# A change to a kernel

A Trainium2 kernel in raw Bass. Each change is traced through the code before it is run; then its result is given, and at the end why.

## The inputs

From the reference program:

~~~python
D_MODEL = 1024
BATCH = 1
SEQ = 256
DEPTH = 2
GRID_W = 64
CTX_LEN = 256
Q_BLOCK = 128
ROPE_THETA = 10000.0
NORM_EPS = 1e-6
GQA_HEADS = 6
GQA_KV_HEADS = 2
GQA_GROUP = GQA_HEADS // GQA_KV_HEADS
HEAD_DIM = 64
MLA_HEADS = 6
MLA_NOPE = 64
MLA_ROPE = 32
MLA_QK = MLA_NOPE + MLA_ROPE
MLA_V = 64
MLA_Q_RANK = 256
MLA_KV_RANK = 128
POOL_WINDOWS = (2, 4, 8, 16)
POOL_GROUPS = len(POOL_WINDOWS)
POOL_GROUP_DIM = 64
POOL_WIDTH = POOL_GROUPS * POOL_GROUP_DIM
MIX_WIDTH = GQA_HEADS * HEAD_DIM + MLA_HEADS * MLA_V + POOL_WIDTH
IN_SIZES = (GQA_HEADS * HEAD_DIM, GQA_KV_HEADS * HEAD_DIM, GQA_KV_HEADS * HEAD_DIM,
            MLA_Q_RANK, MLA_KV_RANK, MLA_ROPE, POOL_WIDTH)
IN_WIDTH = sum(IN_SIZES)
D_FF = 4 * D_MODEL
N_MOD = 6
A_HEADS = 8
A_HEAD_DIM = 64
A_V_DIM = 2 * A_HEAD_DIM
A_WIDTH = A_HEADS * A_V_DIM
B_HEADS = 8
B_QK_DIM = 64
B_V_DIM = 128
B_WIDTH = B_HEADS * B_V_DIM
CONV_WIDTH = 4
CHUNK = 64
EPS = 1e-6
NEG_INIT = -1e30
D_IN = sum(SPLITS)
def setup_inputs(seed=0):
    out = dict(first_inputs(seed))
    for name, value in second_inputs(seed + 1).items():
        if name != "x":
            out[name + "_2"] = value
    return out
def setup_inputs(seed=0):
    import zlib
    import numpy as np
    out = dict(_drawn_inputs(seed))
    spreads = {}
    factors = {'g_q_gqa': 8.0,
     'g_k_gqa': 8.0,
     'g_cq': 8.0,
     'g_ckv': 6.669,
     'g_q_mla': 8.0,
     'g_k_mla': 8.0,
     'ls_pool': 2.789,
     'norm_g_2': 4.148,
     'q_norm_g_2': 8.0,
     'k_norm_g_2': 8.0,
     'lambda_qk_2': 2.895,
     'attn_norm_g_2': 8.0,
     'conv_b_2': 7.731,
     'igate_b_2': 64.0,
     'mlstm_norm_g_2': 8.0}
    for name, (base, spread) in spreads.items():
        noise = np.random.default_rng([zlib.crc32(name.encode()), seed]).standard_normal(out[name].shape)
        drawn = base * np.exp(spread * noise) if base else spread * noise
        out[name] = __import__('jax').numpy.asarray(drawn.astype(out[name].dtype))
    for name, factor in factors.items():
        out[name] = (out[name] * factor).astype(out[name].dtype)
    return out
~~~

## The kernel

This version passes the check below. Parts that the changes do not touch are left out, as marked.

~~~python
import math
from contextlib import ExitStack
import numpy as np
import concourse.bass as bass
from concourse import mybir
F32 = mybir.dt.float32
F32R = mybir.dt.float32r
BF16 = mybir.dt.bfloat16
I32 = mybir.dt.int32
ALU = mybir.AluOpType
ACT = mybir.ActivationFunctionType
AX_X = mybir.AxisListType.X
P = 128
D = 1024
KC = D // P
SEQ = 256
CTX = 256
TOK = CTX + SEQ
LAT = CTX
DEPTH = 2
# ... lines 21 to 23 left out
GQ, GK, HD = 6, 2, 64
MH, MNOPE, MROPE, MV = 6, 64, 32, 64
# ... lines 26 to 32 left out
NH2 = 8
TAPS = 4
# ... lines 35 to 37 left out
RING = 3
SQ = 3
SLOT = 512
SIN_LIMIT = 3.1415925
MS_LAG = 2
# ... lines 43 to 47 left out
BLOCKS = FF // D
# ... lines 49 to 51 left out
RB = {"g": 0, "gq": 8, "gk": 9, "ga": 10, "gm": 11, "cb": 12, "cw": 20, "ib": 52, "fb": 53, "lam": 54}
# ... lines 53 to 70 left out
        for s, half in blocks:
# ... lines 72 to 106 left out
        part = math.floor(left / bits) * bits
# ... lines 108 to 127 left out
    use, count = {}, [0] * 8
    def take(key, bank):
        use[key] = (bank, count[bank])
# ... lines 131 to 138 left out
        for name, kind, banks in units:
# ... lines 140 to 161 left out
        pair = 0
# ... lines 163 to 214 left out
def mlp_slots(i):
    order = []
# ... lines 217 to 222 stand in the diff
        for m in range(4):
# ... lines 224 to 229 stand in the diff
        if i == 0:
# ... lines 231 to 235 left out
        for j, key in enumerate(mlp_slots(i)):
# ... lines 237 to 239 left out
    for l in range(DEPTH):
# ... lines 241 to 244 left out
        for name in ("ga", "gb", "outa", "outb", "wo"):
            slots += [(name, l, n) for n in range(2)]
# ... lines 247 to 264 stand in the diff
    slot_no = {k: n for n, k in enumerate(slots)}
# ... lines 266 to 271 left out
    with ExitStack() as ctx:
# ... lines 273 to 279 left out
        def rounded_view(name, shape):
            return nc.alloc_sbuf_tensor_at(name + "_r", shape, F32R, offset=place[name])
        def sem(name):
            return ctx.enter_context(nc.semaphore(name))
        ps = ctx.enter_context(nc.psum_tensor("ps", [P, 8, 512], F32))
        filled = [sem(f"bank{b}_filled") for b in range(8)]
        drained = [sem(f"bank{b}_drained") for b in range(8)]
        cst = sb("cst", [P, NCONST])
        xT = sb("xT", [P, KC, TOK])
        hT = sb("hT", [P, KC, TOK])
        ring = sb("ring", [P, RING, KC, SLOT])
# ... lines 291 to 294 left out
        w_if = sb("w_if", [P, DEPTH, KC, 16])
# ... lines 296 to 303 left out
        rstd = sb("rstd", [P, 2, 512])
        nt = sb("nt", [P, 2, 512])
        rs = sb("rs", [P, 2, SEQ])
        pb = sb("pb", [P, 3, 512])
        pT = sb("pT", [P, 2, 4, SEQ])
# ... lines 309 to 319 left out
        def region(n, pat=None, **kw):
            v = big[:, at[0]:at[0] + n]
            at[0] += n
            return v.rearrange(pat, **kw) if pat else v
        hT_r = rounded_view("hT", [P, KC, TOK])
        big_r = rounded_view("big", [P, 16384])
        h_hi, h_lo = hT_r, big_r[:, 2 * KC * TOK:3 * KC * TOK].rearrange("p (k t) -> p k t", k=KC)
        hid_hi, hid_lo = (big_r[:, j * KC * TOK:(j + 1) * KC * TOK].rearrange("p (k t) -> p k t", k=KC) for j in range(2))
        gran = big_r[:, 3 * KC * TOK:].rearrange("p (b a k c) -> p b a k c", b=2, a=2, k=KC)
# ... lines 329 to 347 left out
        aqT = region(8 * SEQ, "p (c t) -> p c t", c=8)
        akT = region(8 * SEQ, "p (c t) -> p c t", c=8)
        av_tok = region(2 * D, "p (t d) -> p t d", t=2)
        gazT = region(8 * SEQ, "p (c t) -> p c t", c=8)
# ... lines 352 to 362 stand in the diff
        ang = pb[:, 0, :]
# ... lines 364 to 371 left out
        small_landed = sem("small_landed")
# ... lines 373 to 378 stand in the diff
        hid_ready = sem("hid_ready")
# ... lines 380 to 391 left out
        nt_ready = sem("nt_ready")
        h_ready = sem("h_ready")
# ... lines 394 to 404 left out
        th_ready = sem("th_ready")
        th_used = sem("th_used")
        z_ready = sem("z_ready")
# ... lines 408 to 411 left out
        gated = sem("gated")
        ua_ready = sem("ua_ready")
# ... lines 414 to 416 left out
        dve_chain = sem("dve_chain")
# ... lines 418 to 420 left out
        def bank(key):
            return ps[:, use[key][0], :]
        def await_bank(eng, key):
            b, n = use[key]
            eng.wait_ge(filled[b], n + 1)
        def drain(ins, key):
            ins.then_inc(drained[use[key][0]], 1)
        def await_drained(eng, key):
            b, n = use[key]
            eng.wait_ge(drained[b], n + 1)
# ... lines 431 to 434 left out
        def gain(s, row, rows=P):
            return prm[0:rows, s, row:row + 1]
# ... lines 437 to 460 left out
        def roped_before(tag, part):
            fam, i = tag
            per = len(ROPED) + 2 * MH
# ... lines 464 to 471 stand in the diff
                slot_release.append((late_used, 2 * key[2] + 2))
            elif (key, 3) in gran_no:
                slot_release.append((lo_ready, gran_no[(key, 3)] + 1))
# ... lines 475 to 481 stand in the diff
                if fam == "a":
                    order = [((tag, "n1"), KC, None)]
# ... lines 484 to 490 left out
                for key, chunks, applied in order:
# ... lines 492 to 494 left out
                    sq_release.append((filled[use[key][0]], use[key][1] + 1))
                    if applied is not None:
# ... lines 497 to 507 stand in the diff
            sp.dma_start(cst[:, :], A["consts"]).then_inc(const_landed, 16)
            sp.dma_start(x_tok[:, 0:2, :], A["ctx"][0].rearrange("(t p) d -> p t d", p=P)).then_inc(x_landed, 16)
            sp.dma_start(x_tok[:, 2:4, :], A["x"][0].rearrange("(t p) d -> p t d", p=P)).then_inc(x_landed, 16)
            def source(key):
# ... lines 512 to 520 left out
                if name == "down":
                    half, g = divmod(n, BLOCKS)
# ... lines 523 to 565 left out
        def _(pool):
            chain = [0]
            def link(ins):
                chain[0] += 1
                ins.then_inc(pool_chain, 1)
                pool.wait_ge(pool_chain, chain[0])
# ... lines 572 to 629 left out
            for l in range(DEPTH):
                tag = ("b", l)
# ... lines 632 to 640 stand in the diff
            n_sq = [0]
            n_unit = [0]
            def start_bank(key):
                b, n = use[key]
                assert seen[b] == n, (key, b, n, seen[b])
                seen[b] += 1
                if n:
                    pe.wait_ge(drained[b], n)
                return ps[:, b, :]
            def fill(ins, key):
                ins.then_inc(filled[use[key][0]], 1)
            def slot(key):
                n = slot_no[key]
                pe.wait_ge(slot_landed[n % RING], landed_at[n])
                return ring[:, n % RING, :, :]
            mm = nc.tensor.matmul
# ... lines 657 to 730 left out
            def split_product(n, hi, lo, T):
# ... lines 732 to 738 stand in the diff
                    mm(b[:, 0:T], w_hi[:, k, :], hi(k), start=(k == 0), stop=False)
                    mm(b[:, 0:T], w_hi[:, k, :], lo(k), start=False, stop=False)
                    last = mm(b[:, 0:T], w_lo[:, k, :], hi(k), start=False, stop=(k == KC - 1))
                fill(last, key)
            def plain_product(key, w, m, cols, src, T, k_rows=P):
                b = start_bank(key)
                for k in range(KC):
                    last = mm(b[0:cols, 0:T], w[:, k, m:m + cols], src(k), start=(k == 0), stop=(k == KC - 1))
                fill(last, key)
# ... lines 748 to 750 left out
            for i in range(DEPTH):
# ... lines 752 to 882 left out
                h_seen[0] += KC
# ... lines 884 to 890 stand in the diff
                            split_product(n, lambda k: hid_hi[:, k, t0:TOK], lambda k: hid_lo[:, k, t0:TOK], TOK - t0)
                    if i == 0 and 1 <= j <= N_LATE:
                        late_sum(j - 1)
            for l in range(DEPTH):
# ... lines 895 to 898 left out
                fill(mm(b[:, 0:2], cc("ones", HD), small[0:HD, 16:18], start=True, stop=True), key)
# ... lines 900 to 944 stand in the diff
                for q in range(2):
# ... lines 946 to 958 left out
                for s_ in range(U + 5):
# ... lines 960 to 989 left out
                    if 0 <= p < 2 * NH2 and not odd:
# ... lines 991 to 995 left out
                        mm(b[:, 0:SEQ], vt[:, 0, h * P:(h + 1) * P], pT[:, p % 2, 0, :], start=True, stop=False)
                        fill(mm(b[:, P:SEQ], vt[:, 1, h * P:(h + 1) * P], pT[:, p % 2, 1, P:SEQ], start=False,
# ... lines 998 to 1010 stand in the diff
                for g in range(2):
# ... lines 1012 to 1016 left out
        def _(act):
# ... lines 1018 to 1020 left out
            act_fn = nc.scalar.activation
            def link(ins):
                chain[0] += 1
                ins.then_inc(act_chain, 1)
                act.wait_ge(act_chain, chain[0])
# ... lines 1026 to 1053 left out
            nts = [0]
            n_hi = [0]
            n_hid = [0]
            def hi_to(n):
                for g in range(n_hi[0], n):
# ... lines 1059 to 1067 stand in the diff
                for k in range(KC):
                    nts[0] += 1
                    act.wait_ge(nt_ready, nts[0])
# ... lines 1071 to 1073 left out
                    last.then_inc(h_hi_ready, 1)
            def shift(made, count, i, which, s0, t0):
                act.wait_ge(made, count)
                for k in range(KC):
                    nts[0] += 1
                    act.wait_ge(nt_ready, nts[0])
                    for s in range(s0, 2):
                        act_fn(hT[:, k, s * SEQ:(s + 1) * SEQ], nt[:, k % 2, s * SEQ:(s + 1) * SEQ], ACT.Identity,
                               bias=mod[:, i, which + k, s:s + 1]).then_inc(h_ready, 1)
            def run_units(tag, units):
                n = len(units)
                for j in range(n + MS_LAG):
                    if j < n:
                        name, kind, banks = units[j]
                        if kind == "norm":
# ... lines 1089 to 1094 stand in the diff
                            s0 = 0 if i == 0 else 1
                            await_bank(act, (tag, name, 0))
                            act.wait_ge(padded, i + 1)
                            drain(act_fn(upad[:, int(name[1]), s0:2, PAD:PAD + SEQ],
# ... lines 1099 to 1104 left out
                    if j >= MS_LAG and units[j - MS_LAG][1] == "norm":
                        name = units[j - MS_LAG][0]
                        parts, t0, T, dsts, _, _, width, _ = unit_of(tag, name)
                        reciprocal_root((tag, name, "ms"), parts, T, width)
            for i in range(DEPTH):
# ... lines 1110 to 1126 left out
                for s_ in range(len(units) + 2):
                    if s_ < len(units):
                        u = s_
                        h, s, qt = units[u]
                        keys = sets[s][1] * P
# ... lines 1132 to 1138 left out
                    if 0 <= u:
                        h, s, qt = units[u]
                        tiles, pair = sets[s][1], u // 2
                        await_bank(act, (tag, "t", u))
                        if pair >= 2:
                            await_bank(act, (tag, "o", pair - 2))
                        drain(act_fn(pT[:, pair % 2, 0:tiles, qt * P:(qt + 1) * P],
                                     bank((tag, "t", u))[:, 0:tiles * P].rearrange("p (j q) -> p j q", j=tiles),
                                     ACT.Copy), (tag, "t", u))
                for k in range(KC):
# ... lines 1149 to 1162 stand in the diff
                        k = key[2] % KC
                        if n >= 3:
                            act.wait_ge(up_ready, n - 2)
                        f = sq[:, n % SQ, 0:TOK - t0]
                        drain(act_fn(f, bank(key)[:, 0:TOK - t0], ACT.Relu), key)
                        await_drained(act, key)
                        link(act_fn(f, f, ACT.Square))
                        act_fn(hid_hi[:, k, t0:TOK], f, ACT.Copy).then_inc(hid_ready, 1)
            exps = sum(24 * len(sets_of(j)) for j in range(DEPTH))
            for l in range(DEPTH):
                tag = ("b", l)
                nc.scalar.preload_act_table_set("natural_log_exp_and_others")
                await_bank(act, (tag, "lam"))
                drain(act_fn(small[:, 0:2], bank((tag, "lam"))[:, 0:2], ACT.Exp), (tag, "lam"))
# ... lines 1177 to 1192 stand in the diff
                        act.wait_ge(th_used, n - 1)
                    act_fn(th[:, c % 2, :], zt[:, c % 2, :], ACT.Tanh).then_inc(th_ready, 1)
# ... lines 1195 to 1197 left out
                act_fn(gates[0:8, 2, :], gates[0:8, 2, :], ACT.Ln, bias=epsc[0:8, 1:2]).then_inc(gln_ready, 1)
                tokens_copy("bv", mv_tok)
# ... lines 1200 to 1205 stand in the diff
                        await_drained(act, (tag, "az", c - 2))
                    act_fn(th[:, c % 2, :], bank(key)[:, 0:SEQ], ACT.Tanh, scale=0.5).then_inc(th_ready, 1)
# ... lines 1208 to 1216 stand in the diff
                await_bank(act, key)
                link(act_fn(gcol[:, 0:2, :], bank(key)[:, 0:16].rearrange("p (a h) -> p a h", a=2), ACT.Copy))
                drain(act_fn(gcol[:, 2:4, :], bank(key)[:, 16:32].rearrange("p (a h) -> p a h", a=2), ACT.Exp), key)
# ... lines 1220 to 1223 left out
                for s_ in range(U + 6):
                    if s_ < U:
                        u = s_
                        p, i = divmod(u, 2)
                        h, keys = p % NH2, (i + 1) * P
# ... lines 1229 to 1253 left out
                    if 0 <= p < 2 * NH2:
                        if odd:
                            reciprocal_root((tag, "oms", p), P, SEQ, P)
# ... lines 1257 to 1267 stand in the diff
            n_r = [0]
            V = nc.vector
            def link(ins):
                chain[0] += 1
                ins.then_inc(dve_chain, 1)
                dve.wait_ge(dve_chain, chain[0])
# ... lines 1274 to 1335 left out
            def late_partial(j, q):
# ... lines 1337 to 1340 left out
                for k in (2 * q, 2 * q + 1):
                    for s in range(2):
# ... lines 1343 to 1345 left out
                        else:
                            dve.wait_ge(dve_chain, chain[0] if k == KC - 1 and s or k % 2 == 0 else chain[0] - 1)
                            ins = V.scalar_tensor_tensor(acc, w, c, acc, ALU.mult, ALU.add)
# ... lines 1349 to 1365 left out
            hs = [0]
            nts = [0]
            n_lo = [0]
            n_hid = [0]
            h_his = [0]
            def lo_to(n):
# ... lines 1372 to 1379 stand in the diff
                dve.wait_ge(h_hi_ready, h_his[0])
# ... lines 1381 to 1384 left out
                last.then_inc(h_ready, 1)
# ... lines 1386 to 1406 left out
            def apply_norm(tag, name):
                parts, t0, T, dsts, gains, _, width, _ = unit_of(tag, name)
# ... lines 1409 to 1414 left out
            def sine_product(tag, name):
# ... lines 1416 to 1421 left out
                drain(V.tensor_tensor(rs[0:parts, n % 2, :], bank(key)[0:parts, 0:SEQ], sin[0:parts, :], ALU.mult), key)
# ... lines 1423 to 1429 stand in the diff
                        await_bank(dve, (tag, name, 0))
                        drain(V.tensor_copy(v_tok[:, :, :], bank((tag, name, 0))[:, :].rearrange("p (t c) -> p t c", t=4)),
                              (tag, name, 0))
                    elif name == "kr":
                        await_bank(dve, (tag, name, 0))
                        drain(V.tensor_copy(krT[0:MROPE, :], bank((tag, name, 0))[0:MROPE, :]), (tag, name, 0))
# ... lines 1436 to 1450 left out
            for i in range(DEPTH):
# ... lines 1452 to 1463 left out
                for s_ in range(len(units) + 4):
# ... lines 1465 to 1485 left out
                    if 0 <= u and u % 2 == 1:
                        h, s, _ = units[u]
# ... lines 1488 to 1496 left out
                for c in range(2):
# ... lines 1498 to 1500 left out
                    drain(V.tensor_scalar(mixT[:, 6 + c, cols], bank(key)[:, cols], gain(i, RA["ls"] + c), None, ALU.mult),
# ... lines 1502 to 1515 stand in the diff
                        k = key[2] % KC
                        dve.wait_ge(hid_ready, n + 1)
                        V.tensor_tensor(hid_lo[:, k, t0:TOK], sq[:, n % SQ, 0:TOK - t0],
                                        hid_hi[:, k, t0:TOK].bitcast(F32), ALU.subtract).then_inc(up_ready, 1)
# ... lines 1520 to 1528 left out
            for l in range(DEPTH):
                tag = ("b", l)
                s = DEPTH + l
                V.tensor_tensor(small[0:HD, 16:18], prm[0:HD, s, RB["lam"]:RB["lam"] + 4:2],
                                prm[0:HD, s, RB["lam"] + 1:RB["lam"] + 4:2], ALU.mult).then_inc(lam_prod, 1)
# ... lines 1534 to 1554 stand in the diff
                        for j in range(1, TAPS):
                            last = V.scalar_tensor_tensor(z, convb[:, c % 2, j:j + SEQ], tap(j), z, ALU.mult, ALU.add)
                            if j < TAPS - 1:
                                link(last)
                        last.then_inc(z_ready, 1)
# ... lines 1560 to 1573 left out
                V.tensor_tensor(G(2), G(2), G(3), ALU.subtract).then_inc(gabs_ready, 1)
                dve.wait_ge(gln_ready, l + 1)
                link(V.tensor_tensor(G(3), G(3), G(2), ALU.subtract))
                link(V.tensor_tensor_scan(G(7), G(3), G(8), 0.0, ALU.add, ALU.add))
                link(V.tensor_tensor(G(4), G(0), G(7), ALU.subtract))
# ... lines 1579 to 1592 stand in the diff
                                                 ALU.mult), key)
# ... lines 1594 to 1597 left out
                for s_ in range(U + 6):
                    if s_ < U and s_ // 2 < NH2:
                        u = s_
                        i = u % 2
                        keys = (i + 1) * P
# ... lines 1603 to 1632 left out
                    if 0 <= p < 2 * NH2 and odd:
# ... lines 1634 to 1657 stand in the diff
                for g in range(2):
# ... lines 1659 to 1676 left out
~~~

## The check

Each version is built for the chip and then run in the instruction-level simulator with its race detector on. The run must end, and the outputs must be finite and agree with the reference within bounds. A version can fail by a data race, a semaphore race, a deadlock, NaN or inf, wrong values, a read of memory that it has not written, or a refusal by the build. The simulator fills memory that was never written with NaN and refuses most reads of bytes that still belong to an earlier tile. The race detector takes semaphore waits and drains, with what follows from them, as order. Queue order serves between TensorE's matmuls and transposes, except in the row-tile case below; on another engine it does not order a compute instruction's write after an earlier compute instruction's read, whatever the distance. It also counts as data races, when nothing orders them, two engines on one PSUM bank and 32-partition quadrant, reads included; two matmuls from different row tiles of one tiling mode into one bank and quadrant; and two Pool instructions in which different Q7 cores both read or both write the same 16 partitions, the cores being counted from each operand's start partition. A wait on an engine's compute instruction covers its earlier compute instructions. Most reads of SBUF or PSUM bytes last written under another tensor's name are refused, padding included.

## Change 1, to the kernel above

~~~diff
--- before.py
+++ after.py
@@ -217,6 +217,9 @@
     for n in range(BLOCKS):
         order += [("up", i, 2 * n), ("up", i, 2 * n + 1), ("down", i, n), ("down", i, BLOCKS + n)]
     return order
+BEFORE = ("aq", "ak", "av", "bqk", "bv", "az", "bo", "bz")
+AFTER = ("ga", "gb", "outa", "outb", "wo")
+MLP_BUFS, B_BUFS = 2, 3
 def granules_of(i):
     g = []
     for name, _, n in mlp_slots(i):
@@ -224,6 +227,25 @@
             key = (("a", i), "up", 4 * n + m) if name == "up" else (("a", i), "down", n % BLOCKS, n // BLOCKS * 4 + m)
             g.append(((name, i, n), m, key))
     return g
+def granules_b(l):
+    b = ("b", l)
+    before, after = [], []
+    for name in BEFORE[:-2]:
+        for n in range(2):
+            for m in range(4):
+                if name in ("av", "bv"):
+                    product = (b, name, 2 * n + 1) if m == 3 else None
+                elif name in ("aq", "ak"):
+                    product = (b, f"{name}{4 * n + m}", 0)
+                else:
+                    product = (b, name, 4 * n + m)
+                before.append(((name, l, n), m, product))
+    for n in range(2):
+        for m in range(4):
+            before += [((name, l, n), m, (b, name, 4 * n + m)) for name in BEFORE[-2:]]
+    for name in AFTER:
+        after += [((name, l, n), m, (b, name, 4 * n + m)) for n in range(2) for m in range(4)]
+    return before, after
 def plan_slots():
     slots = []
     for i in range(DEPTH):
@@ -247,18 +269,12 @@
     return slots
 def last_product(key):
     name, i, n = key
-    a, b = ("a", i), ("b", i)
+    a = ("a", i)
     if name == "mod":
         return (a, "modrow", n)
     if name == "win":
         return [(a, "k", 0), (a, "v", 0), (a, "p1", 0)][n]
-    if name == "wout":
-        return (a, name, 4 * n + 3)
-    if name in ("aq", "ak"):
-        return (b, f"{name}{4 * n + 3}", 0)
-    if name in ("av", "bv"):
-        return (b, name, 2 * n + 1)
-    return (b, name, 4 * n + 3)
+    return (a, name, 4 * n + 3)
 def program(nc, A, out):
     use = plan_banks()
     slots = plan_slots()
@@ -352,11 +368,23 @@
         mqkT = region(8 * SEQ, "p (c t) -> p c t", c=8)
         mv_tok = region(2 * D, "p (t d) -> p t d", t=2)
         gbzT = region(8 * SEQ, "p (c t) -> p c t", c=8)
-        hbT = region(8 * SEQ, "p (c t) -> p c t", c=8)
-        tgaT, tgbT, uT = aqT, akT, av_tok.rearrange("p t d -> p (t d)").rearrange("p (c t) -> p c t", c=8)
-        oaT = hT[:, :, SEQ:TOK]
+        tgaT, tgbT = aqT, akT
         convb = nt[:, :, 0:SEQ + TAPS - 1]
         zt = rs
+        def over(t):
+            return big_r[:, t * 8 * SEQ:(t + 1) * 8 * SEQ].rearrange("p (c t) -> p c t", c=8)
+        xT_r = rounded_view("xT", [P, KC, TOK])
+        pT_r = rounded_view("pT", [P, 2, KC, P])
+        hb1_hi, hb1_lo = hT_r[:, :, 0:SEQ], xT_r[:, :, 0:SEQ]
+        oa_hi, oa_lo = hT_r[:, :, SEQ:TOK], over(3)
+        ob_hi, ob_lo = over(7), over(6)
+        u_hi, u_lo = over(2), xT_r[:, :, 0:SEQ]
+        def pair(region):
+            v = region.rearrange("p c t -> p (c t)").rearrange("p (a k c) -> p a k c", a=2, k=KC)
+            return v[:, 0], v[:, 1]
+        bufs_before = [(hT_r[:, :, SEQ:SEQ + P], hT_r[:, :, SEQ + P:TOK]), pair(over(7)), (pT_r[:, 0], pT_r[:, 1])]
+        bufs_after = [pair(over(4)), pair(over(5)), (pT_r[:, 0], pT_r[:, 1])]
+        ot = rs
         th = w_ukv[:, 0, 0:2 * SEQ].rearrange("p (a t) -> p a t", a=2)
         gates = w_uq[0:8, :, :, :].rearrange("p a b c -> p (a b c)")[:, 0:9 * SEQ].rearrange("p (a t) -> p a t", a=9)
         y_tok = ring[:, 0, 0:4, :].rearrange("p a b -> p (a b)").rearrange("p (t d) -> p t d", t=2)
@@ -373,6 +401,7 @@
         wpool_zeroed = sem("wpool_zeroed")
         pos_landed = sem("pos_landed")
         slot_landed = [sem(f"slot{r}_landed") for r in range(RING)]
+        gran_used = sem("gran_used")
         hi_ready = sem("hi_ready")
         lo_ready = sem("lo_ready")
         h_hi_ready = sem("h_hi_ready")
@@ -464,8 +493,34 @@
             if fam == "a":
                 return i * per + (len(ROPED) if part else 0)
             return DEPTH * per + 16 * i
-        granules = [g for i in range(DEPTH) for g in granules_of(i)]
+        granules, gran_bufs, gran_before, gran_cap = [], [], [], []
+        first_gran = {}
+        def phase(name, gs, bufs):
+            first_gran[name] = len(granules)
+            for j, g in enumerate(gs):
+                granules.append(g)
+                gran_bufs.append(bufs[j % len(bufs)])
+                gran_before.append(len(granules) - 1 - len(bufs) if j >= len(bufs) else None)
+                gran_cap.append(first_gran[name] + len(gs))
+        for i in range(DEPTH):
+            phase(("mlp", i), granules_of(i), [(gran[:, r, 0], gran[:, r, 1]) for r in range(2)])
+        for l in range(DEPTH):
+            before, after = granules_b(l)
+            phase(("before", l), before, bufs_before)
+            phase(("after", l), after, bufs_after)
         gran_no = {(key, m): n for n, (key, m, _) in enumerate(granules)}
+        gran_of = {product: n for n, (_, _, product) in enumerate(granules) if product}
+        gran_release, n_used = [], 0
+        for _, _, product in granules:
+            if product:
+                b, n = use[product]
+                gran_release.append((filled[b], n + 1))
+            else:
+                n_used += 1
+                gran_release.append((gran_used, n_used))
+        def split_by(key):
+            n = gran_of[key]
+            return min(n + 1 + (MLP_BUFS if key[0][0] == "a" else B_BUFS), gran_cap[n])
         slot_release = []
         for key in slots:
             if key[0] == "mod" and key[1] == 1:
@@ -475,7 +530,7 @@
             else:
                 b, n = use[last_product(key)]
                 slot_release.append((filled[b], n + 1))
-        sq_release, rstd_release, n_used, h_total, nt_total = [], [], 0, 0, 0
+        sq_release, rstd_release, n_used, nt_total = [], [], 0, 0
         for fam in ("a", "b"):
             for i in range(DEPTH):
                 tag = (fam, i)
@@ -497,11 +552,10 @@
                         rstd_release.append((drained[use[applied][0]], use[applied][1] + 1))
                     elif fam == "a":
                         nt_total += KC
-                        h_total += KC * (2 if key[1] == "n1" else 1)
                         rstd_release.append((nt_ready, nt_total))
                     else:
-                        h_total += KC
-                        rstd_release.append((h_ready, h_total))
+                        nt_total += KC
+                        rstd_release.append((nt_ready, nt_total))
         block = ctx.enter_context(nc.Block())
         @block.sync
         def _(sp):
@@ -632,9 +686,19 @@
                 rope_units(tag, units_b(), 0)
                 for p in range(2 * NH2):
                     h = p % NH2
-                    dst, gate = (oaT[:, h, :], gazT[:, h, :]) if p < NH2 else (hbT[:, h, :], gbzT[:, h, :])
+                    gate, hi, lo = (gazT, oa_hi, oa_lo) if p < NH2 else (gbzT, ob_hi, ob_lo)
+                    o = ot[:, p % 2, :]
                     await_drained(pool, (tag, "o", p))
-                    nc.gpsimd.tensor_tensor(dst, dst, gate, ALU.mult).then_inc(gated, 1)
+                    link(nc.gpsimd.tensor_tensor(o, o, gate[:, h, :], ALU.mult))
+                    link(nc.gpsimd.tensor_copy(hi[:, h, :], o))
+                    nc.gpsimd.tensor_tensor(lo[:, h, :], o, hi[:, h, :].bitcast(F32), ALU.subtract).then_inc(gated, 1)
+                for c in range(8):
+                    await_drained(pool, (tag, "outa", c))
+                    await_drained(pool, (tag, "outb", c))
+                    link(nc.gpsimd.tensor_tensor(tgaT[:, c, :], tgaT[:, c, :], zt[:, c % 2, :], ALU.add))
+                    link(nc.gpsimd.tensor_copy(u_hi[:, c, :], tgaT[:, c, :]))
+                    nc.gpsimd.tensor_tensor(u_lo[:, c, :], tgaT[:, c, :], u_hi[:, c, :].bitcast(F32), ALU.subtract)\
+                        .then_inc(ua_ready, 1)
         @block.tensor
         def _(pe):
             seen = [0] * 8
@@ -732,7 +796,7 @@
                 key = granules[n][2]
                 b = start_bank(key)
                 pe.wait_ge(lo_ready, n + 1)
-                w_hi, w_lo = gran[:, n % 2, 0], gran[:, n % 2, 1]
+                w_hi, w_lo = gran_bufs[n]
                 for k in range(KC):
                     if granules[n][0][0] == "down" and n % 16 == 8:
                         pe.wait_ge(up_ready, n // 16 * KC + k + 1)
@@ -884,7 +948,7 @@
                 pe.wait_ge(h_ready, h_seen[0])
                 for j, (name, _, _) in enumerate(mlp_slots(i)):
                     for m in range(4):
-                        n = len(granules) // DEPTH * i + 4 * j + m
+                        n = first_gran["mlp", i] + 4 * j + m
                         if name == "up":
                             split_product(n, lambda k: h_hi[:, k, t0:TOK], lambda k: h_lo[:, k, t0:TOK], TOK - t0)
                         else:
@@ -900,45 +964,48 @@
                 squares((tag, "n1"), cc("ones"), P, SEQ, KC)
                 h_seen[0] += KC
                 pe.wait_ge(h_ready, h_seen[0])
-                held = {}
-                src = lambda k: hT[:, k, 0:SEQ]
+                h_hi_at, h_lo_at = (lambda k: hb1_hi[:, k, :]), (lambda k: hb1_lo[:, k, :])
                 def main(name):
-                    c = int(name[2:])
-                    if c % 4 == 0:
-                        held["w"] = slot((name[:2], l, c // 4))
-                    plain_product((tag, name, 0), held["w"], (c % 4) * P, P, src, SEQ)
+                    split_product(gran_of[(tag, name, 0)], h_hi_at, h_lo_at, SEQ)
                 run_units(tag, units_b(), main)
                 def tokens_product(name):
                     for n in range(2):
-                        w = slot((name, l, n))
-                        for t in range(2):
-                            key = (tag, name, 2 * n + t)
-                            b = start_bank(key)
-                            for k in range(KC):
-                                last = mm(b[:, :], hT[:, k, t * P:(t + 1) * P], w[:, k, :], start=(k == 0),
-                                          stop=(k == KC - 1))
-                            fill(last, key)
-                def features_product(name, src):
-                    for n in range(2):
-                        w = slot((name, l, n))
+                        keys = [(tag, name, 2 * n + t) for t in range(2)]
+                        banks = [start_bank(key) for key in keys]
                         for m in range(4):
-                            plain_product((tag, name, 4 * n + m), w, m * P, P, src, SEQ)
+                            g = gran_no[(name, l, n), m]
+                            pe.wait_ge(lo_ready, g + 1)
+                            w_hi, w_lo = gran_bufs[g]
+                            for t in range(2):
+                                o = banks[t][:, m * P:(m + 1) * P]
+                                for k in range(KC):
+                                    x_hi, x_lo = (x[:, k, t * P:(t + 1) * P] for x in (hb1_hi, hb1_lo))
+                                    mm(o, x_hi, w_hi[:, k, :], start=(k == 0), stop=False)
+                                    mm(o, x_hi, w_lo[:, k, :], start=False, stop=False)
+                                    last = mm(o, x_lo, w_hi[:, k, :], start=False, stop=(k == KC - 1))
+                                if m == 3:
+                                    fill(last, keys[t])
+                            if m < 3:
+                                last.then_inc(gran_used, 1)
+                def features_product(name, hi, lo):
+                    for c in range(8):
+                        split_product(gran_of[(tag, name, c)], hi, lo, SEQ)
                 tokens_product("av")
-                features_product("bqk", src)
+                features_product("bqk", h_hi_at, h_lo_at)
                 key = (tag, "bif")
                 b = start_bank(key)
                 for g in range(2):
                     for k in range(KC):
-                        last = mm(b[0:NH2, g * SEQ:(g + 1) * SEQ], w_if[:, l, k, g * NH2:(g + 1) * NH2], src(k),
-                                  start=(k == 0), stop=(k == KC - 1))
+                        for part in (hb1_hi, hb1_lo):
+                            last = mm(b[0:NH2, g * SEQ:(g + 1) * SEQ], w_if[:, l, k, g * NH2:(g + 1) * NH2],
+                                      part[:, k, :].bitcast(F32), start=(k == 0 and part is hb1_hi),
+                                      stop=(k == KC - 1 and part is hb1_lo))
                 fill(last, key)
                 tokens_product("bv")
-                features_product("az", src)
-                for n in range(2):
-                    wo_, wz_ = slot(("bo", l, n)), slot(("bz", l, n))
-                    for m in range(4):
-                        plain_product((tag, "bo", 4 * n + m), wo_, m * P, P, src, SEQ)
-                        plain_product((tag, "bz", 4 * n + m), wz_, m * P, P, src, SEQ)
+                features_product("az", h_hi_at, h_lo_at)
+                for c in range(8):
+                    for name in ("bo", "bz"):
+                        split_product(gran_of[(tag, name, c)], h_hi_at, h_lo_at, SEQ)
                 key = (tag, "gT")
                 b = start_bank(key)
                 pe.wait_ge(gscan_ready, l + 1)
@@ -998,13 +1065,13 @@
                                 stop=True), (tag, "o", p))
                     if 0 <= p < 2 * NH2 and odd:
                         squares((tag, "oms", p), cc("ones"), P, SEQ, 1)
-                features_product("ga", src)
-                features_product("gb", src)
+                features_product("ga", h_hi_at, h_lo_at)
+                features_product("gb", h_hi_at, h_lo_at)
                 pe.wait_ge(gated, 2 * NH2 * (l + 1))
-                features_product("outa", lambda k: oaT[:, k, :])
-                features_product("outb", lambda k: hbT[:, k, :])
+                features_product("outa", lambda k: oa_hi[:, k, :], lambda k: oa_lo[:, k, :])
+                features_product("outb", lambda k: ob_hi[:, k, :], lambda k: ob_lo[:, k, :])
                 pe.wait_ge(ua_ready, 8 * (l + 1))
-                features_product("wo", lambda k: uT[:, k, :])
+                features_product("wo", lambda k: u_hi[:, k, :], lambda k: u_lo[:, k, :])
             for c in range(KC):
                 await_drained(pe, (("b", DEPTH - 1), "wo", c))
             for t in range(2):
@@ -1059,9 +1126,9 @@
                     key, m, _ = granules[g]
                     r = slot_no[key] % RING
                     act.wait_ge(slot_landed[r], landed_at[slot_no[key]])
-                    if g % (len(granules) // DEPTH) >= 2:
-                        await_bank(act, granules[g - 2][2])
-                    act_fn(gran[:, g % 2, 0], ring[:, r, :, m * P:(m + 1) * P], ACT.Copy).then_inc(hi_ready, 1)
+                    if gran_before[g] is not None:
+                        act.wait_ge(*gran_release[gran_before[g]])
+                    act_fn(gran_bufs[g][0], ring[:, r, :, m * P:(m + 1) * P], ACT.Copy).then_inc(hi_ready, 1)
                 n_hi[0] = max(n_hi[0], n)
             def shift_hi(i, s0):
                 act.wait_ge(modB_made, i + 1)
@@ -1089,6 +1156,8 @@
                             parts, t0, T, dsts, _, _, _, _ = unit_of(tag, name)
                             for c in range(len(dsts)):
                                 await_bank(act, (tag, name, c))
+                                if tag[0] == "b":
+                                    hi_to(split_by((tag, name, c)))
                                 square(bank((tag, name, c))[0:parts, 0:T], parts, T)
                         elif name in ("p0", "p1"):
                             i = tag[1]
@@ -1149,14 +1218,14 @@
                     await_drained(act, (tag, "wout", k))
                     square(xT[:, k, t0:TOK], P, TOK - t0)
                 reciprocal_root((tag, "n2"), P, TOK - t0, D)
-                g0 = len(granules) // DEPTH * i
-                g1 = g0 + len(granules) // DEPTH
+                g0 = first_gran["mlp", i]
+                g1 = gran_cap[g0]
                 hi_to(g0 + 2)
                 shift_hi(i, s0)
                 for g in range(g0, g1):
                     key = granules[g][2]
                     await_bank(act, key)
-                    hi_to(min(g + 3, g1))
+                    hi_to(split_by(key))
                     if key[1] == "up":
                         n = n_hid[0]
                         n_hid[0] += 1
@@ -1177,16 +1246,38 @@
                 for k in range(KC):
                     await_drained(act, (("a", DEPTH - 1), "down", BLOCKS - 1, k) if l == 0 else (("b", l - 1), "wo", k))
                     square(xT[:, k, LAT:TOK], P, SEQ)
+                    if k == 3:
+                        hi_to(first_gran["before", l] + 2)
                 reciprocal_root((tag, "n1"), P, SEQ, D)
+                for k in range(KC):
+                    nts[0] += 1
+                    act.wait_ge(nt_ready, nts[0])
+                    act_fn(hb1_hi[:, k, :], nt[:, k % 2, 0:SEQ], ACT.Copy).then_inc(h_hi_ready, 1)
+                hi_to(first_gran["before", l] + 3)
                 run_units(tag, units_b())
                 def tokens_copy(name, dst):
                     for n in range(4):
                         half, t = divmod(n, 2)
+                        if t == 0:
+                            hi_to(gran_no[(name, l, half), 3] + B_BUFS)
                         await_bank(act, (tag, name, n))
+                        if t == 1:
+                            hi_to(split_by((tag, name, n)))
                         drain(act_fn(dst[:, t, half * 512:(half + 1) * 512], bank((tag, name, n))[:, :], ACT.Copy),
                               (tag, name, n))
                 tokens_copy("av", av_tok)
-                for c in range(8):
+                await_drained(act, (tag, "ak7", 0))
+                for c in range(9):
+                    if c < 8:
+                        key = (tag, "bqk", c)
+                        await_bank(act, key)
+                        hi_to(split_by(key))
+                        if c >= 2:
+                            act.wait_ge(z_ready, 8 * l + c - 1)
+                        drain(act_fn(convb[:, c % 2, TAPS - 1:], bank(key)[:, 0:SEQ], ACT.Copy), key)
+                    if c == 0:
+                        continue
+                    c -= 1
                     n = 8 * l + c
                     act.wait_ge(z_ready, n + 1)
                     if n >= 2:
@@ -1200,6 +1291,7 @@
                 for c in range(8):
                     key = (tag, "az", c)
                     await_bank(act, key)
+                    hi_to(split_by(key))
                     if c < 2:
                         act.wait_ge(th_used, 8 * l + 7 + c)
                     else:
@@ -1208,9 +1300,11 @@
                 for c in range(8):
                     key = (tag, "bo", c)
                     await_bank(act, key)
+                    hi_to(split_by(key))
                     drain(act_fn(gbzT[:, c, :], bank(key)[:, 0:SEQ], ACT.Tanh, scale=0.5), key)
                     key = (tag, "bz", c)
                     await_bank(act, key)
+                    hi_to(split_by(key))
                     await_drained(act, (tag, "az", 6 + c) if c < 2 else (tag, "bz", c - 2))
                     act_fn(th[:, c % 2, :], bank(key)[:, 0:SEQ], ACT.Tanh, scale=0.5).then_inc(th_ready, 1)
                 key = (tag, "gT")
@@ -1257,11 +1351,14 @@
                         else:
                             await_bank(act, (tag, "o", p))
                             square(bank((tag, "o", p))[:, 0:SEQ], P, SEQ)
+                hi_to(first_gran["after", l] + B_BUFS)
                 for name, dst in (("ga", tgaT), ("gb", tgbT)):
                     for c in range(8):
                         key = (tag, name, c)
                         await_bank(act, key)
+                        hi_to(split_by(key))
                         drain(act_fn(dst[:, c, :], bank(key)[:, 0:SEQ], ACT.Tanh, scale=0.5), key)
+                hi_to(gran_cap[first_gran["after", l]])
         @block.vector
         def _(dve):
             chain = [0]
@@ -1372,8 +1469,8 @@
                 for g in range(n_lo[0], n):
                     key, m, _ = granules[g]
                     dve.wait_ge(hi_ready, g + 1)
-                    V.tensor_tensor(gran[:, g % 2, 1], ring[:, slot_no[key] % RING, :, m * P:(m + 1) * P],
-                                    gran[:, g % 2, 0].bitcast(F32), ALU.subtract).then_inc(lo_ready, 1)
+                    V.tensor_tensor(gran_bufs[g][1], ring[:, slot_no[key] % RING, :, m * P:(m + 1) * P],
+                                    gran_bufs[g][0].bitcast(F32), ALU.subtract).then_inc(lo_ready, 1)
                 n_lo[0] = max(n_lo[0], n)
             def h_rest(i, k, s0):
                 h_his[0] += 1
@@ -1423,7 +1520,9 @@
                 n_rot[0] += 1
             def run_units(tag, units):
                 pend = []
-                for name, kind, _ in units:
+                for j, (name, kind, _) in enumerate(units):
+                    if tag[0] == "b":
+                        lo_to(split_by((tag, units[min(j + MS_LAG, len(units) - 1)][0], 0)))
                     if kind == "norm":
                         apply_norm(tag, name)
                     elif name == "v":
@@ -1502,14 +1601,14 @@
                           key)
                 for m in range(KC):
                     residual((tag, "wout", m), m, i, 16, s0)
-                g0 = len(granules) // DEPTH * i
-                g1 = g0 + len(granules) // DEPTH
+                g0 = first_gran["mlp", i]
+                g1 = gran_cap[g0]
                 modulated_norm(i, 1, s0)
                 lo_to(g0 + 2)
                 t0 = s0 * SEQ
                 for g in range(g0, g1):
                     key = granules[g][2]
-                    lo_to(min(g + 3, g1))
+                    lo_to(split_by(key))
                     if key[1] == "up":
                         n = n_hid[0]
                         n_hid[0] += 1
@@ -1534,21 +1633,32 @@
                 await_drained(dve, (tag, "lam"))
                 link(V.tensor_tensor(small[:, 2:3], small[:, 1:2], small[:, 0:1], ALU.subtract))
                 link(V.tensor_scalar(small[:, 2:3], small[:, 2:3], -lambda_init(l), None, ALU.add))
+                lo_to(first_gran["before", l] + 2)
                 n = newton((tag, "n1"), P, SEQ, D)
-                for k in range(KC):
-                    V.scalar_tensor_tensor(hT[:, k, 0:SEQ], xT[:, k, LAT:TOK], gain(s, RB["g"] + k), rstd[:, n % 2, 0:SEQ],
-                                           ALU.mult, ALU.mult).then_inc(h_ready, 1)
+                for k in range(KC + 2):
+                    if k >= 2:
+                        h_his[0] += 1
+                        dve.wait_ge(h_hi_ready, h_his[0])
+                        V.tensor_tensor(hb1_lo[:, k - 2, :], nt[:, k % 2, 0:SEQ], hb1_hi[:, k - 2, :].bitcast(F32),
+                                        ALU.subtract).then_inc(h_ready, 1)
+                        hs[0] += 1
+                    if k < KC:
+                        dve.wait_ge(h_ready, hs[0])
+                        V.scalar_tensor_tensor(nt[:, k % 2, 0:SEQ], xT[:, k, LAT:TOK], gain(s, RB["g"] + k),
+                                               rstd[:, n % 2, 0:SEQ], ALU.mult, ALU.mult).then_inc(nt_ready, 1)
                 if l == 0:
                     link(V.memset(gates[0:8, 8, :], 0.0))
                 run_units(tag, units_b())
                 dve.wait_ge(roped, roped_before(tag, 0) + 16)
                 link(V.memset(convb[:, :, 0:TAPS - 1], 0.0))
+                lo_to(split_by((tag, "av", 3)))
                 for c in range(9):
                     if c < 8:
                         key = (tag, "bqk", c)
-                        await_bank(dve, key)
-                        drain(V.tensor_copy(convb[:, c % 2, TAPS - 1:], bank(key)[:, 0:SEQ]), key)
+                        lo_to(split_by(key))
                         await_drained(dve, key)
+                        if c >= 2:
+                            dve.wait_ge(th_used, 8 * l + c - 1)
                         z = zt[:, c % 2, :]
                         tap = lambda j: gain(s, RB["cw"] + 8 * j + c)
                         link(V.tensor_scalar(z, convb[:, c % 2, 0:SEQ], tap(0), gain(s, RB["cb"] + c), ALU.mult, ALU.add))
@@ -1579,14 +1689,17 @@
                 link(V.tensor_tensor_scan(G(5), G(4), G(4), -3.0e38, ALU.max, ALU.max))
                 link(V.scalar_tensor_tensor(G(6), G(7), -1.0, G(5), ALU.mult, ALU.subtract))
                 V.tensor_scalar(G(5), G(5), -1.0, None, ALU.mult).then_inc(gscan_ready, 1)
+                lo_to(split_by((tag, "bv", 3)))
                 for c in range(8):
                     key = (tag, "az", c)
+                    lo_to(split_by(key))
                     dve.wait_ge(th_ready, 24 * l + 8 + c + 1)
                     await_bank(dve, key)
                     drain(V.scalar_tensor_tensor(gazT[:, c, :], th[:, c % 2, :], 1.0, bank(key)[:, 0:SEQ], ALU.add,
                                                  ALU.mult), key)
                 for c in range(8):
                     key = (tag, "bz", c)
+                    lo_to(split_by(key))
                     dve.wait_ge(th_ready, 24 * l + 16 + c + 1)
                     await_bank(dve, key)
                     drain(V.scalar_tensor_tensor(zt[:, c % 2, :], th[:, c % 2, :], 1.0, bank(key)[:, 0:SEQ], ALU.add,
@@ -1634,24 +1747,33 @@
                         h = p % NH2
                         n = newton((tag, "oms", p), P, SEQ, P)
                         key = (tag, "o", p)
-                        dst, g = (oaT[:, h, :], RB["ga"]) if p < NH2 else (hbT[:, h, :], RB["gm"])
-                        drain(V.scalar_tensor_tensor(dst, bank(key)[:, 0:SEQ], gain(s, g), rstd[:, n % 2, 0:SEQ], ALU.mult,
+                        g = RB["ga"] if p < NH2 else RB["gm"]
+                        if p >= 2:
+                            dve.wait_ge(gated, 2 * NH2 * l + p - 1)
+                        drain(V.scalar_tensor_tensor(ot[:, p % 2, :], bank(key)[:, 0:SEQ], gain(s, g), rstd[:, n % 2, 0:SEQ], ALU.mult,
                                                      ALU.mult), key)
+                lo_to(first_gran["after", l] + B_BUFS)
+                lo_to(split_by((tag, "gb", 7)))
                 for c in range(8):
                     key = (tag, "outa", c)
                     await_bank(dve, key)
-                    drain(V.scalar_tensor_tensor(uT[:, c, :], tgaT[:, c, :], 1.0, bank(key)[:, 0:SEQ], ALU.add, ALU.mult),
+                    lo_to(split_by(key))
+                    drain(V.scalar_tensor_tensor(tgaT[:, c, :], tgaT[:, c, :], 1.0, bank(key)[:, 0:SEQ], ALU.add, ALU.mult),
                           key)
                 for c in range(8):
                     key = (tag, "outb", c)
                     await_bank(dve, key)
+                    lo_to(split_by(key))
+                    if c >= 2:
+                        dve.wait_ge(ua_ready, 8 * l + c - 1)
+                    else:
+                        dve.wait_ge(gated, 2 * NH2 * (l + 1))
                     drain(V.scalar_tensor_tensor(zt[:, c % 2, :], tgbT[:, c, :], 1.0, bank(key)[:, 0:SEQ], ALU.add,
                                                  ALU.mult), key)
-                    await_drained(dve, key)
-                    V.tensor_tensor(uT[:, c, :], uT[:, c, :], zt[:, c % 2, :], ALU.add).then_inc(ua_ready, 1)
                 for c in range(8):
                     key = (tag, "wo", c)
                     await_bank(dve, key)
+                    lo_to(split_by(key))
                     drain(V.scalar_tensor_tensor(xT[:, c, LAT:TOK], bank(key)[:, 0:SEQ], 0.5, xT[:, c, LAT:TOK], ALU.mult,
                                                  ALU.add), key)
             for t in range(2):
~~~

### Trace

1. Hunks in order.
 - Granule planning: `granules_b` gives 64 "before" and 40 "after" granules per layer. `last_product` loses its b cases.
 - Views: `over(t)` on `big_r`; `xT_r` and `pT_r`; hi/lo pairs for h, oa, ob and u; three buffers per b phase; `ot = rs`; `hbT` goes.
 - `gran_used` is new. `phase` fills `gran_before` and `gran_cap`; `gran_release` and `split_by` come after it. `rstd_release` for b uses `nt_ready`.
 - Pool: multiply, hi, lo per head, then the u sum.
 - PE: split products in b, and two token banks open together.
 - ACT: `hi_to` calls, h hi copies, convb copies.
 - DVE: `lo_to` calls, the h lo loop, waits on `th_used`, `gated` and `ua_ready`.

2. Layout. `big` has 16384 elements and each b region is 2048: aq 0, ak 1, av 2, gaz 3, mqk 4, mv 5, gbz 6, formerly hb 7, which fills it exactly. MLP `gran` starts at 3*4096 = 12288, so `gran[:,0]` is over(6) and `gran[:,1]` is over(7). `pT` holds 2*4*256 = 2048 elements and `pT_r` 2*8*128 = 2048. The lines that fill `place` for xT and pT are left out.

3. Does the early `hi_to(first_gran["before", l] + 2)` at k == 3 overwrite over(7) while down products 4..7 of the last MLP still read it? Only down k=3 is awaited there. However, ACT's MLP loop ran `await_bank(act, key)` for every g up to g1, so all products had completed. The same fact frees hT_r latent columns from the up products. For l = 1, `wo` k=3 drained comes after PE's outa and outb reads of oa_hi and ob_hi.

4. Buffer reuse. Granule j of a b phase waits for the release of j-3. Token granules m 0..2 release through `gran_used`, counted in granule order by PE; m=3 releases through the filled count of bank t=1. DVE's lo write waits `hi_ready, g + 1`, which follows ACT's release wait. PE waits `lo_ready, n + 1`, so hi and lo are both present.

5. Token deadlock? At t == 0, ACT makes hi through g3+2, where g3 is the m=3 granule. g3 needs only m=0 released and g3+2 needs m=2; PE supplies both before m=3. At t == 1 it makes g3+3 after that bank filled. PE opens both banks before filling either, so they must differ; the `take` lines are left out. Each quarter's start clears written bits of the bank but not data, as the Trainium skill's PSUM page says, and no finished quarter is accumulated again.

6. Units deadlock? DVE at unit j calls `lo_to(split_by(unit j+2))`, the last hi being granule j+5. ACT makes it at unit j+2, once that bank is filled. PE needs lo of j+2, which DVE emits first in the same call. Unit 0: hi 5 needs product 2 filled and lo 2 done. Unit 15: capped at name ak7, it needs av m 0..2 and product ak7. DVE would need ms(j), after main j+2, in any case. No cycle.

7. h split. DVE at k=2 waits for ACT's hi 0, writes lo 0, then waits `h_ready` before rewriting `nt[:,0]`. That covers both readers. Eight `nt_ready` and eight `h_ready` increments match `nt_total += KC` and PE's `h_seen += KC`. The earlier value of `hs` is set on unseen lines. xT context columns are written and read as xT_r from here on, while every printed b use of xT is LAT:TOK.

8. Conv. ACT copies into convb, which is nt. For c = 0 it waits for ak7 drained, a DVE instruction later than the nt reads. For c=2 it waits z_ready 8l+1, so conv 0 finished. DVE's memset touches columns 0:3, disjoint from the copy. DVE writes zt for c=2 after th_used 8l+1, signalled in its iteration 1; c=7 needs 8l+6, signalled in iteration 6. DVE's lo at c needs ACT at bqk c, and ACT before it needs z_ready of c-2 at most. Closed.

9. Gates and az/bo/bz. ACT's and DVE's gate exchange needs only bif, which PE issues before bv. bqk7 gives hi and lo for bv m 0..2, and the bv lo call comes after `gscan_ready`, which does not need bv. At az7, lo reaches bo1; at bz c, ACT's waits reach back to bz c-2, already drained. No cycle.

10. Attention output. Pool reads gaz[h], writes o in place, then oa_hi and oa_lo, with `link` between. oa_lo[h] lies on gaz[h], already read under its own name. oa_hi covers before-buffer 0, last used by granule 63 (bz7); "o" 0 drained follows it through PE order. DVE's `ot` write for p waits gated 2*NH2*l+p-1: p=2 needs 1, p=15 needs 14. Pool touches only SBUF, 128 partitions from start 0.

11. After phase. ACT writes over(4), over(5) and pT_r after `reciprocal_root` of oms 15, which follows every score and value product on PE. Granule 62 used pT_r before attention, and the "t" banks follow it. Is tgaT written when DVE reads it at outa 0? `lo_to(split_by((tag, "gb", 7)))` waits for a hi copy issued after all ga tanhs. For tgb, outa 0's own `lo_to` needs a hi from the final `hi_to(gran_cap...)`, issued after gb7's tanh. Both close.

12. u sum. outb 0 and 1 wait gated 2*NH2*(l+1) before zt, which is ot; outb c waits ua_ready 8l+c-1, and c=7 needs 8l+6. u_hi on over(2) follows the last av read, and u_lo on xT_r follows gb, since outb drained comes after gb on PE. PE waits ua_ready 8(l+1) before wo. lo reaches wo 2 at outb 7, so wo 0 can start.

13. Ring. b slots now release on `lo_ready` at m=3. ACT's ring read precedes that lo. bo and bz together hold two of three slots. The bif matmul takes both operands as fp32 by bitcast, start only at hi k=0 and stop only at lo k=7.

14. Forecast. No printed line leaves an access unordered or a wait unmet. The riskiest new access is the early write to over(7) beside the last MLP products, closed by ACT's `await_bank(act, key)` over all g. What remains open is unseen: the token bank assignment, `hs`, and `place`. A pass is expected.

Verdict before the run: it passes the check (chance of passing: 77 in 100).

### Result

The version passed the check.

## Why change 1 passed

A near version failed with a data race:

~~~text
RaceCondition: Single-core race (core 0)
WRITE(rs_68) without proper synchronization with prior op READ(rs_68) which is DVE instruction #1265, but this WRITE is only synchronized with DVE instructions through #1263.
Prior Instruction I-20458 : DVE TensorScalarPtr wait:S[th_ready]>=1 out=[dt.float32@big_53_set+8192:[[16384, 128], [1, 256]]] in=[dt.float32@w_ukv_sb_55_set:[[1536, 128], [1, 256]], 1, dt.float32@rs_68_set:[[512, 128], [1, 256]]] op0=AluOpType.add reverse0=False op1=AluOpType.mult reverse1=False apply_transpose=False is_tensor_scalar_addr=False is_scalar_tensor_tensor=True is_tensor_tensor_scan=False negate_second_output=False  update:S[th_used]++1
[cut]
~~~

From that version to this one:

~~~diff
--- before.py
+++ after.py
@@ -1658,4 +1658,6 @@
                         lo_to(split_by(key))
                         await_drained(dve, key)
+                        if c >= 2:
+                            dve.wait_ge(th_used, 8 * l + c - 1)
                         z = zt[:, c % 2, :]
                         tap = lambda j: gain(s, RB["cw"] + 8 * j + c)
~~~

The easiest place to break was the double buffer `zt`, which is `rs`. Before the change, DVE made the convolution copy itself: `drain(V.tensor_copy(convb...` followed by `await_drained(dve, key)`. A wait on its own newer instruction also covered its earlier read of `zt`. The change moves the copy to ACT, so the same `await_drained` now waits on an ACT increment. ACT's copy for c=2 waits `z_ready` at 8l+1, meaning that convolution 0 was written. It does not show that the product reading that z has finished.

Added line: `dve.wait_ge(th_used, 8 * l + c - 1)`. The near version differs only by lacking this wait. Its message names a DVE read of `rs_68` that waits `th_ready` >= 1, increments `th_used` and writes at big+8192, which is `mqkT` (4 × 2048). That is the c=0 product, issued in iteration 1. The unsynchronized write is likely the first write of `zt[:, 0, :]` at c=2; the message does not name it. With the line, c=2 waits for 8l+1, exactly that product's increment.

The rule comes from the check and the message: DVE queue order does not order a write after an earlier read. The Trainium skill calls the VectorE queue strict FIFO and measures a stale same-engine read after write. It does not settle this reverse case on the chip (not run).

The trace in hindsight. Step 8 decided it: it set the `zt` write at c=2 against `th_used` 8l+1, and c=7 against 8l+6, and both recount correctly. It did not say that moving the copy to ACT had removed the old protection. Step 3 is loose in "Only down k=3 is awaited there": by k == 3 the loop has awaited `down` 0 to 3; its closure through `await_bank(act, key)` holds. Step 6 is false for units after 0 in "which DVE emits first in the same call": the call at unit j-1 already emits lo through granule j+4, so only unit 0 emits lo of j+2 in its own call; PE is served earlier, and the conclusion stands. Step 13 is inexact about the bitcast: only the `part` operand is bitcast, `w_if` is passed as it is. Step 14 named the over(7) write as riskiest, while the near version broke at `zt`. Steps 2, 5 and 7 left `place`, the token banks and `hs` to unprinted lines; the pass settles these for the simulator only.

To carry over. When a copy moves from one engine to another, list what the old engine's wait on its own copy also covered, and check that each double-buffer write still waits for the last read of that half, including a read on the same engine.
